# A change to a kernel

A Trainium2 kernel in Tile. Each change is traced through the code before it is run; then its result is given, and at the end why.

## The inputs

From the reference program:

~~~python
D_MODEL = 1024
BATCH = 1
SEQ = 2048
DEPTH = 1
DEC_BATCH = 1
DEC_SEQ = 64
PAST_LEN = 4096
CHUNK = 64
D_MIX = D_MODEL
D_DELTA = D_MIX // 2
D_POOL = D_MIX - D_DELTA
N_DHEADS = 4
HEAD_DIM = D_DELTA // N_DHEADS
D_QKV = 3 * D_DELTA
CONV_W = 4
POOL_WINDOWS = (2, 4, 8, 16)
N_POOL_GROUPS = len(POOL_WINDOWS)
POOL_GROUP = D_POOL // N_POOL_GROUPS
POOL_HIST = max(POOL_WINDOWS) - 1
D_IN = D_QKV + D_DELTA + 2 * N_DHEADS + D_POOL
D_FF = -(-8 * D_MODEL // (3 * 256)) * 256
EPS = 1e-6
kernel_name = "hybrid_gdn_pool_stream_step"
_drawn_inputs = setup_inputs
def setup_inputs(seed: int = 0) -> dict:
    key = jax.random.key(seed)
    ks = jax.random.split(key, 24)
    nrm = lambda k, shape, s: jax.random.normal(k, shape, jnp.float32) * s
    dt = jnp.exp(jax.random.uniform(ks[8], (DEPTH, N_DHEADS), jnp.float32, np.log(1e-3), np.log(0.1)))
    return {
        "x_prompt": nrm(ks[0], (BATCH, SEQ, D_MODEL), 1.0),
        "x_sample": nrm(ks[1], (DEC_BATCH, DEC_SEQ, D_MODEL), 1.0),
        "state_conv": nrm(ks[2], (DEPTH, DEC_BATCH, CONV_W - 1, D_QKV), 1.0),
        "state_delta": nrm(ks[3], (DEPTH, DEC_BATCH, N_DHEADS, HEAD_DIM, HEAD_DIM), 0.3),
        "state_pool": nrm(ks[4], (DEPTH, DEC_BATCH, POOL_HIST, D_POOL), 1.0),
        "norm1_w": 1.0 + nrm(ks[5], (DEPTH, D_MODEL), 0.05),
        "w_in": nrm(ks[6], (DEPTH, D_MODEL, D_IN), D_MODEL ** -0.5),
        "conv_w": nrm(ks[7], (DEPTH, CONV_W, D_QKV), CONV_W ** -0.5),
        "a_log": jnp.log(jax.random.uniform(ks[9], (DEPTH, N_DHEADS), jnp.float32, 1.0, 16.0)),
        "dt_bias": dt + jnp.log(-jnp.expm1(-dt)),
        "onorm_w": 1.0 + nrm(ks[10], (DEPTH, HEAD_DIM), 0.05),
        "pool_w": nrm(ks[11], (DEPTH, N_POOL_GROUPS, POOL_GROUP, POOL_GROUP), POOL_GROUP ** -0.5),
        "pool_scale": 1.0 + nrm(ks[12], (DEPTH, D_POOL), 0.1),
        "w_out": nrm(ks[13], (DEPTH, D_MIX, D_MODEL), D_MIX ** -0.5),
        "norm2_w": 1.0 + nrm(ks[14], (DEPTH, D_MODEL), 0.05),
        "w_gate": nrm(ks[15], (DEPTH, D_MODEL, D_FF), D_MODEL ** -0.5),
        "w_up": nrm(ks[16], (DEPTH, D_MODEL, D_FF), D_MODEL ** -0.5),
        "w_down": nrm(ks[17], (DEPTH, D_FF, D_MODEL), D_FF ** -0.5),
        "normf_w": 1.0 + nrm(ks[18], (D_MODEL,), 0.05),
    }
def setup_inputs(seed=0):
    import zlib
    import numpy as np
    out = dict(_drawn_inputs(seed))
    spreads = {}
    factors = {'onorm_w': 2.68}
    for name, (base, spread) in spreads.items():
        noise = np.random.default_rng([zlib.crc32(name.encode()), seed]).standard_normal(out[name].shape)
        drawn = base * np.exp(spread * noise) if base else spread * noise
        out[name] = __import__('jax').numpy.asarray(drawn.astype(out[name].dtype))
    for name, factor in factors.items():
        out[name] = (out[name] * factor).astype(out[name].dtype)
    return out
~~~

## The kernel

This version passes the check below. Parts that the changes do not touch are left out, as marked.

~~~python
from contextlib import ExitStack
import concourse.bass as bass
import concourse.tile as tile
from concourse import mybir
from concourse._compat import with_exitstack
F16 = mybir.dt.float16
BF16 = mybir.dt.bfloat16
F32 = mybir.dt.float32
F32R = mybir.dt.float32r
AF = mybir.ActivationFunctionType
ALU = mybir.AluOpType
PSUM = bass.MemoryType.PSUM
DRAM = bass.MemoryType.DRAM
P = 128
D = 1024
KT = D // P
SEQ = 2048
DEC = 64
NTOK = SEQ + DEC
C = 128
NF = 22
EPS = 1e-6
NH = 4
WIN = (2, 4, 8, 16)
HP = 15
PB = (512, 512, 512, 512)
NB = tuple(n + (DEC if j == 0 else 0) for j, n in enumerate(PB))
T0 = tuple(sum(NB[:j]) for j in range(len(NB)))
NBLK = len(PB)
MB = max(NB)
SO = PB[0] + 3
PSO = PB[0] + HP
NB2 = 3
TB2 = NTOK // NB2
N2 = TB2 // 2
YX = PB[0] + 3 + DEC
PX = PB[0] + 2 * HP + DEC
SUBS2 = ((0, N2), (N2, N2))
FGROUPS = (4, 4, 4, 4, 3, 3)
FW = ("11", "S2", "12", "S1", "S4", "S3", "22")
FH = ("11", "T2", "21", "T1", "22", "T3", "T4")
OUT_AFTER = 1
@with_exitstack
def hybrid_kernel(ctx, tc, a, o):
    nc = tc.nc
    act = nc.scalar.activation
    tt = nc.vector.tensor_tensor
    ts = nc.vector.tensor_scalar
    stt = nc.vector.scalar_tensor_tensor
    clock = {"pe": 0.0}
    chains = []
    def cost(n, dt):
        clock["pe"] += n * (1.67e-3 if dt == F32 else 0.427e-3) + 0.005
    def mm(out, lhsT, rhs, start, stop):
        nc.tensor.matmul(out, lhsT, rhs, start=start, stop=stop)
        n = 1
        for d in out.shape[1:]:
            n *= d
        cost(n, rhs.dtype)
    def transpose(out, in_, identity):
        nc.tensor.transpose(out, in_, identity)
        cost(out.shape[-1], F16)
    class Chain:
        def __init__(self, gen, after=0.0):
            self.gen, self.at, self.gate, self.done = gen, clock["pe"] + after, None, False
            chains.append(self)
        def step(self):
            try:
                r = next(self.gen)
            except StopIteration:
                self.done = True
                chains.remove(self)
                return
            if callable(r):
                self.gate, r = r, 0.0
            self.at = clock["pe"] + r
        def wait(self):
            drain(lambda: self.done)
        def runnable(self):
            if self.gate is not None and self.gate():
                self.gate = None
            return self.gate is None
    def pump():
        for c in list(chains):
            if c.runnable() and c.at <= clock["pe"]:
                c.step()
    def drain(until=lambda: False):
        while chains and not until():
            c = min((c for c in chains if c.runnable()), key=lambda c: c.at)
            if c.at > clock["pe"]:
                clock["lost"] = clock.get("lost", 0) + c.at - clock["pe"]
                clock["pe"] = c.at
            c.step()
    nc.scalar.preload_act_table_set("natural_log_exp_and_others")
    cpool = ctx.enter_context(tc.tile_pool(name="cpool", bufs=1))
    wpool = ctx.enter_context(tc.tile_pool(name="wpool", bufs=1))
    opool = ctx.enter_context(tc.tile_pool(name="opool", bufs=1))
    dpool = ctx.enter_context(tc.tile_pool(name="dpool", bufs=1, space=DRAM))
    pp1 = ExitStack()
    psp = pp1.enter_context(tc.tile_pool(name="psp", bufs=1, space=PSUM))
    psq = {}
    bp = ctx.enter_context(tc.tile_pool(name="bp", bufs=1))
    p1 = ExitStack()
    cp1 = p1.enter_context(tc.tile_pool(name="cp1", bufs=1))
    gp = p1.enter_context(tc.tile_pool(name="gp", bufs=1))
    x2d = dpool.tile([KT, P, NTOK], F32, tag="x2d", name="x2d")
    hpd = dpool.tile([NB2, 7, 4, P, N2], F32, tag="hpd", name="hpd")
    def psmm(name):
        if psq:
            return psg(name)
        return psp.tile([P, 512], F32, tag="mm", name=name, bufs=PSM)
    def psg(name):
        if psq:
            return psq["pool"].tile([P, 512], F32, tag="b", name=name, bufs=8)
        return psp.tile([P, 512], F32, tag="g", name=name, bufs=8 - PSM)
    x0 = [opool.tile([P, 4, NB[0]], F32, tag="op", name=f"x0_{i}", bufs=2) for i in range(2)]
    S0 = (0, NB[0] // 2), (NB[0] // 2, NB[0] // 2)
    for lo, n in S0:
        for i in range(2):
            nc.sync.dma_start(out=x0[i][:, :, lo : lo + n],
                              in_=a["xT"][4 * i : 4 * i + 4, :, lo : lo + n].rearrange("k p t -> p k t"))
    CW = a["consts"].shape[1]
    consts = cp1.tile([P, CW], F32, tag="consts", name="consts")
    ones = cpool.tile([P, P], F32, tag="ones", name="ones")
    nc.vector.memset(ones, 1.0)
    epsc = cpool.tile([P, 1], F32, tag="epsc", name="epsc")
    nc.vector.memset(epsc, EPS)
    onec = cpool.tile([P, 1], F32, tag="onec", name="onec")
    nc.vector.memset(onec, 1.0)
    qeps = cpool.tile([P, 1], F32, tag="qeps", name="qeps")
    nc.vector.memset(qeps, P * EPS * EPS)
    nw = cpool.tile([P, 3 * KT], F32, tag="nw", name="nw")
    nc.sync.dma_start(out=nw, in_=a["nw"])
    n1w, n2w, nfw = (nw[:, i * KT : (i + 1) * KT] for i in range(3))
    plan = []
    for j in range(NBLK):
        win = [("win", m) for m in range(21)]
        at = 5 + 4 * OUT_AFTER
        plan += win[:at] + ([("wout", m) for m in range(KT)] if j else []) + win[at:]
    plan += [("wout", m) for m in range(KT)] + [("wout3", 0)]
    groups, f0 = [], 0
    for G in FGROUPS:
        groups.append((f0, G))
        f0 += G
    order = []
    for b in range(NB2):
        for f in range(NF):
            order.append(("gu", b, f))
        for gi, (f0, G) in enumerate(groups):
            order.insert(order.index(("gu", b, f0 + G)) + 1 if gi < len(groups) - 2 else len(order), ("dn", b, gi))
    for op in order:
        if op[0] == "gu":
            plan.append(("gu", op[2]))
        else:
            plan += [("dn", m, *groups[op[2]]) for m in range(KT)]
    ready = []
    state = {"at": 0}
    wq = {}
    def wtiles(nm, second=False):
        pool, x = (wq["pool"], "2") if second else (wpool, "")
        at = state["at"]
        return (lambda: pool.tile([P, 512], F32, tag="wraw" + x, name=f"wr{nm}_{at}", bufs=3 if second else 4),
                lambda: pool.tile([P, 2, 512], F32R, tag="wsp" + x, name=f"ws{nm}_{at}", bufs=4))
    def wsplit(t, raw, n=512, eng=None):
        nc.scalar.copy(t[:, 0, :n], raw[:, :n])
        (eng or nc.vector).tensor_tensor(out=t[:, 1, :n], in0=raw[:, :n], in1=t[:, 0, :n].bitcast(F32), op=ALU.subtract)
    def prep():
        key = plan[state["at"]]
        state["at"] += 1
        if key[0] in ("win", "wout", "wout3"):
            parts = []
            for i in range(2):
                raw, t = (f() for f in wtiles(f"p{i}"))
                if key[0] == "wout3":
                    nc.sync.dma_start(out=raw.rearrange("p (m c) -> p m c", c=P),
                                      in_=a["wout"][4 * i : 4 * i + 4, :, 3 * P : 4 * P].rearrange("m p c -> p m c"))
                else:
                    nc.sync.dma_start(out=raw, in_=a[key[0]][key[1]][:, 512 * i : 512 * i + 512])
                wsplit(t, raw)
                parts.append(t)
        elif key[0] == "dn":
            _, m, f0, G = key
            raw, parts = (f() for f in wtiles("d", m % 2 == 0))
            nc.sync.dma_start(out=raw[:, : G * P], in_=a["wd"][m][:, f0 * P : (f0 + G) * P])
            wsplit(parts, raw, G * P, nc.gpsimd if m in DPOOL else nc.vector)
        else:
            parts = prep_strassen(key)
        ready.append((key, parts))
    def prep_strassen(key):
        q = {f"{i}{j}": a[nm][key[1]][:, (j - 1) * 512 : j * 512]
             for i, nm in ((1, "wg"), (2, "wu")) for j in (1, 2)}
        raw = {}
        for nm, src in (("11", "11"), ("S1", "21"), ("22", "22"), ("12", "12")):
            raw[nm] = wtiles(nm)[0]()
            nc.sync.dma_start(out=raw[nm], in_=q[src])
        for nm in ("S3", "S2", "S4"):
            raw[nm] = wtiles(nm, True)[0]()
        gt = nc.gpsimd.tensor_tensor
        gt(out=raw["S3"], in0=raw["11"], in1=raw["S1"], op=ALU.subtract)
        gt(out=raw["S1"], in0=raw["S1"], in1=raw["22"], op=ALU.add)
        gt(out=raw["S2"], in0=raw["S1"], in1=raw["11"], op=ALU.subtract)
        gt(out=raw["S4"], in0=raw["12"], in1=raw["S2"], op=ALU.subtract)
        t = {}
        for i, nm in enumerate(FW):
            t[nm] = wtiles(nm, i % 2 == 1)[1]()
            wsplit(t[nm], raw[nm], 512, nc.gpsimd if nm in WPOOL else nc.vector)
        return t
    def weights_ahead():
        while state["at"] < len(plan) and len(ready) < AHEAD + 1:
            if plan[state["at"]][0] in ("gu", "dn") and not wq:
                return
            prep()
    def weights(*key):
        weights_ahead()
        k, hl = ready.pop(0)
        assert k == key, (k, key)
        return hl
    def dense(ps, w, acts, lo, n, at=lambda k: (k // 4, k % 4)):
        for i, (k, t) in enumerate(acts):
            wp, c = at(k)
            ks = slice(c * P, (c + 1) * P)
            for q, (wi, ai) in enumerate(((0, 0), (0, 1), (1, 0))):
                mm(ps[:, :n], w[wp][:, wi, ks], t[:, ai, lo : lo + n],
                   start=(i == 0 and q == 0), stop=(i == len(acts) - 1 and q == 2))
            pump()
    def product(nm, w, acts):
        ps = psg(nm)[:, :N2]
        for i, t in enumerate(acts):
            ks = slice(i * P, (i + 1) * P)
            for q, (wi, ai) in enumerate(((0, 0), (0, 1), (1, 0))):
                mm(ps, w[:, wi, ks], t[:, ai, :], start=(i == 0 and q == 0), stop=(i == len(acts) - 1 and q == 2))
            pump()
        return ps
    def split(dst, sl, src):
        nc.scalar.copy(dst[:, 0, sl], src)
        tt(dst[:, 1, sl], src, dst[:, 0, sl].bitcast(F32), ALU.subtract)
    class Block:
        def __init__(self, j):
            self.j, self.t0, self.NB, self.PB = j, T0[j], NB[j], PB[j]
            self.dec = j == 0
            self.o = None
            self.nch = self.PB // C
            self.subs = S0 if self.dec else ((0, self.NB),)
            def segs(sample):
                if not self.dec:
                    return [(0, 0, self.PB, 0)]
                cut = S0[1][0]
                return [(0, 0, cut, 0), (1, 0, self.PB - cut, cut), (1, self.PB - cut, DEC, sample)]
# ... lines 249 to 251 left out
    def stream_x(src, nm, t0, width):
        def get(k, lo, n):
            t = wpool.tile([P, 512], F32, tag="xs", name=f"{nm}{k}_{t0 + lo}", bufs=4)
            nc.sync.dma_start(out=t[:, :n], in_=src[k, :, t0 + lo : t0 + lo + n])
            return t[:, :n]
        return get
    def rstd_pe(tag, r, src, subs, pool, ttag, tbufs):
        for lo, n in subs:
            rs = r[:, lo : lo + n]
            ps = psg(f"rp{tag}{lo}")
            for k in range(KT):
                sq = pool.tile([P, n], F32, tag=ttag, name=f"sq{k}{tag}{lo}", bufs=tbufs)
                act(sq[:, :n], src(k, lo, n), AF.Square)
                mm(ps[:, :n], ones, sq[:, :n], start=k == 0, stop=k == KT - 1)
            act(rs, ps[:, :n], AF.Ln, bias=epsc, scale=1.0 / D)
            act(rs, rs, AF.Exp, scale=-0.5)
            yield (lo, n)
    def rstd(tag, r, src, subs, pool, ttag, tbufs, eng):
        for lo, n in subs:
            rs = r[:, lo : lo + n]
            for k in range(KT):
                x = src(k, lo, n)
                if k == 0:
                    act(rs, x, AF.Square)
                else:
                    sq = pool.tile([P, n], F32, tag=ttag, name=f"sq{k}{tag}{lo}", bufs=tbufs)
                    act(sq[:, :n], x, AF.Square)
                    eng.tensor_tensor(out=rs, in0=rs, in1=sq[:, :n], op=ALU.add)
                yield LAT_STAT
            yield 3 * LAT_STAT
            ps = psg(f"rp{tag}{lo}")
            mm(ps[:, :n], ones, rs, start=True, stop=True)
            act(rs, ps[:, :n], AF.Ln, bias=epsc, scale=1.0 / D)
            act(rs, rs, AF.Exp, scale=-0.5)
    def run(gen):
        for _ in gen:
            pass
    from_x0 = lambda k, lo, n: x0[k // 4][:, k % 4, lo : lo + n]
    def norm_stats(B):
        B.r = cpool.tile([P, TB2], F32, tag="r", name=f"rn{B.j}")
        if B.j == 0:
            B.stats = rstd_pe("n1_0", B.r, from_x0, S0, gp, "ext", 4)
        else:
            Chain(rstd(f"n1_{B.j}", B.r, stream_x(a["xT"], "xa", B.t0, B.NB), [(0, B.NB)], gp, "ext", 4, nc.gpsimd))
    def norm_apply(B):
        hh = [bp.tile([P, 4, 2, MB], F32R, tag=f"h{i}", name=f"h{i}_{B.j}") for i in range(2)]
        B.h = [(k, hh[k // 4][:, k % 4]) for k in range(KT)]
        src = stream_x(a["xT"], "xb", B.t0, B.NB)
        for lo, n in B.stats if B.j == 0 else [(0, B.NB)]:
            for k in range(KT):
                t = from_x0(k, lo, n) if B.j == 0 else src(k, lo, n)
                stt(t, t, n1w[:, k : k + 1], B.r[:, lo : lo + n], ALU.mult, ALU.mult)
                split(B.h[k][1], slice(lo, lo + n), t)
    def project(B, m):
        w = weights("win", m)
        out = []
        for lo, n in B.subs:
            ps = psmm(f"pp{B.j}_{m}_{lo}")
            dense(ps, w, B.h, lo, n)
            out.append(ps)
        return out
    B = Block(0)
    norm_stats(B)
    norm_apply(B)
    weights_ahead()
    nc.sync.dma_start(out=consts, in_=a["consts"])
    names = {}
    at = 0
    for nm, w in CONSTS:
# ... lines 321 to 329 left out
    sphist = names["spool"].rearrange("p (m t) -> p m t", t=HP)
    Ss = names["sdelta"].rearrange("p (h v) -> p h v", v=P)
    coef = cp1.tile([64, 1], F32, tag="coef", name="coef")
    act(coef, alog, AF.Exp)
    ts(coef, coef, -1.0, None, ALU.mult)
    selp = cp1.tile([64, 4, 1], F32R, tag="selp", name="selp")
    nc.vector.tensor_copy(selp, names["sel"][:64].unsqueeze(2))
    seln = cp1.tile([64, 4, 1], F32R, tag="seln", name="seln")
    ts(seln, names["sel"][:64].unsqueeze(2), -1.0, None, ALU.mult)
    lm_f = gp.tile([P, 8, P], F32, tag="w2", name="lm_f", bufs=2)
    nc.sync.dma_start(out=lm_f, in_=a["lmask"])
    lmask = cp1.tile([P, 7, P], F16, tag="lmask", name="lmask")
    nc.vector.tensor_copy(lmask, lm_f[:, :7])
    negm = cp1.tile([P, P], BF16, tag="negm", name="negm")
    nc.vector.tensor_copy(negm, lm_f[:, 7])
    id16 = cp1.tile([P, P], F16, tag="id16", name="id16")
    nc.vector.tensor_copy(id16, ident)
    idbf = cp1.tile([P, P], BF16, tag="idbf", name="idbf")
    nc.vector.tensor_copy(idbf, ident)
    chist = cp1.tile([P, 12, 3], F32, tag="chist", name="chist")
    nc.vector.memset(chist, 0.0)
    phist = cp1.tile([P, 4, HP], F32, tag="phist", name="phist")
    nc.vector.memset(phist, 0.0)
    Sp = cp1.tile([P, NH, P], F32, tag="Sp", name="Sp")
    nc.vector.memset(Sp, 0.0)
    def bc(t, nch, n):
        return t.unsqueeze(1).to_broadcast([t.shape[0], nch, n])
    class Gdn:
        def __init__(self, tag, B, h, Yqk, Yvz, off, n, nch, c0, S, otok):
            self.tag, self.B, self.h, self.Yqk, self.Yvz = tag, B, h, Yqk, Yvz
            self.off, self.n, self.nch, self.c0, self.S, self.otok = off, n, nch, c0, S, otok
            self.small = "s" if n < C else ""
            self.prior, self.done, self.front_done = None, False, False
            self.W = n * nch
        def gt(self, shape, dt, t, bufs=1, n=""):
            return gp.tile(shape, dt, tag=t + self.small, name=f"{t}{n}_{self.tag}", bufs=2 if t == "osq" else 1 if self.small else bufs)
        def big(self, dt, t, bufs=1, n=""):
            return self.gt([P, 1, DEC] if self.small else [P, 4, C], dt, t, bufs, n)
        def three(self, ps):
            return ps[: self.n, : self.W].rearrange("p (c n) -> p c n", n=self.n)
        def front(self):
            tag, h, n, nch, off, W, c0, B = self.tag, self.h, self.n, self.nch, self.off, self.W, self.c0, self.B
            Yqk, gt, big, three = self.Yqk, self.gt, self.big, self.three
            EC, Ghl = B.EC, B.Ghl
            sl = slice(off, off + W)
            cs = slice(0, nch)
            ksq = gt([P, 2, DEC] if self.small else [P, 2, YX], F32, "w2", 2)
            act(ksq[:, 0, :W], Yqk[:, 1, sl], AF.Square)
            yield 1.5
            kn = self.kn = gt([P, 3, 4], F32, "kn", 3)
# ... lines 380 to 390 left out
            EG = big(F32, "T32", n="g")
            act(EG[:, cs], gb[:, :W].rearrange("p (c n) -> p c n", n=n), AF.Exp)
            EL = self.EL = gt([P, 4, 1], F32, "EL", 3)
# ... lines 394 to 404 left out
            U = big(F32, "Gst")
# ... lines 406 to 419 left out
            T = V = None
            nlev = n.bit_length() - 1
            for l in range(nlev):
# ... lines 423 to 448 left out
                T, V = Tn, Vn
                yield LAT_TV
            F = big(F32, "F")
# ... lines 452 to 457 left out
            X = V
            for i in range(2):
# ... lines 460 to 466 left out
                X = Xn
# ... lines 468 to 519 left out
        def all(self):
            yield from self.front()
            self.front_done = True
            if self.prior is not None:
                yield lambda: self.prior.done
            yield from self.seq()
            self.done = True
    def rows(B):
        j, YW, nch = B.j, B.YW, B.nch
        Ghl = B.Ghl = gp.tile([64, SO + P], F32R, tag="Ghl", name=f"Ghl{j}", bufs=2)
        EC = B.EC = gp.tile([P, 5, 12], F32, tag="EC", name=f"EC{j}", bufs=2)
        xr = gp.tile([64, YX], F32, tag="w2", name=f"xr{j}", bufs=2)
        er = gp.tile([64, YX], F32, tag="w2", name=f"er{j}", bufs=2)
# ... lines 533 to 541 left out
        Rt = gp.tile([96, YX], F32, tag="w2", name=f"Rt{j}", bufs=2)
        nc.gpsimd.memset(Rt[64:96], 0.0)
        ts(Rt[:64, :YW], er[:, :YW], coef, None, ALU.mult)
        chunks = [(c * C, C) for c in range(nch)] + ([(SO, DEC)] if B.dec else [])
        for lo, n in chunks:
            nc.vector.tensor_tensor_scan(Rt[0:4, lo : lo + n], ones[0:4, :n], Rt[0:4, lo : lo + n], 0.0,
                                         ALU.mult, ALU.add)
        for c, (lo, n) in enumerate(chunks):
            ts(Rt[64:68, lo : lo + n], Rt[0:4, lo : lo + n], Rt[0:4, lo + n - 1 : lo + n], -1.0,
# ... lines 551 to 555 left out
        if B.dec:
            act(EC[:DEC, nch, :], pc[:DEC, 12 * nch : 12 * nch + 12], AF.Exp)
            nc.vector.memset(Ghl.bitcast(F32), 0.0)
        nc.vector.tensor_copy(Ghl[0:32, :YW], Rt[0:32, :YW])
        tt(Ghl[32:64, :YW], Rt[0:32, :YW], Ghl[0:32, :YW].bitcast(F32), ALU.subtract)
    def head_project(B, h):
        j, YW = B.j, B.YW
        if len(heads) > 1:
            drain(lambda: all(g.done for g in heads[-2]))
        Yqk = gp.tile([P, 2, YX], F32, tag="Yqk", name=f"Yqk{j}_{h}", bufs=2)
        Yvz = gp.tile([P, 2, YX], F32, tag="Yvz", name=f"Yvz{j}_{h}", bufs=2)
        Yi = [Yqk[:, 0], Yqk[:, 1], Yvz[:, 0], Yvz[:, 1]]
        if B.dec:
            nc.gpsimd.memset(Yi[3][:, B.PB : SO], 0.0)
        for i in range(3):
            m = 4 * i + h
            ext = gp.tile([P, PX], F32, tag="ext", name=f"ext{j}_{m}", bufs=4)
            nc.gpsimd.tensor_copy(ext[:, 0:3], chist[:, m, :])
            if B.dec:
                nc.gpsimd.tensor_copy(ext[:, SO : SO + 3], schist[:, m, :])
            pp = project(B, 1 + 4 * h + i)
            for p, b, n, dst in B.segs:
                nc.scalar.copy(ext[:, 3 + dst : 3 + dst + n], pp[p][:, b : b + n])
            nc.gpsimd.tensor_copy(chist[:, m, :], ext[:, B.PB : B.PB + 3])
            if B.dec:
                nc.sync.dma_start(out=o["csamp"][m], in_=ext[:, SO + DEC : SO + DEC + 3])
            ts(Yi[i][:, :YW], ext[:, 0:YW], convw[:, m, 0:1], None, ALU.mult)
            for t in range(1, 4):
                stt(Yi[i][:, :YW], ext[:, t : t + YW], convw[:, m, t : t + 1], Yi[i][:, :YW], ALU.mult, ALU.add)
        pp = project(B, 4 + 4 * h)
        for p, b, n, dst in B.segs:
            nc.scalar.copy(Yi[3][:, dst : dst + n], pp[p][:, b : b + n])
        for nm, Yt in (("a", Yqk), ("b", Yvz)):
            E = gp.tile([P, 2, YX], F32, tag="w2", name=f"E{nm}{B.j}_{h}", bufs=2)
            act(E[:, :, :YW], Yt[:, :, :YW], AF.Exp, scale=-1.0)
            act(E[:, :, :YW], E[:, :, :YW], AF.Ln, bias=onec)
            act(E[:, :, :YW], E[:, :, :YW], AF.Exp, scale=-1.0)
            tt(Yt[:, :, :YW], Yt[:, :, :YW], E[:, :, :YW], ALU.mult)
        out = [Gdn(f"p{j}_{h}", B, h, Yqk, Yvz, 0, C, B.nch, 0, Sp, 0)]
        if B.dec:
            out.append(Gdn(f"s{j}_{h}", B, h, Yqk, Yvz, SO, DEC, 1, B.nch, Ss, B.PB))
        return out
    def pool_group(B, g, pp):
        j, PW, win = B.j, B.PW, WIN[g]
        pe = gp.tile([P, PX], F32, tag="ext", name=f"pe{j}_{g}", bufs=4)
        nc.gpsimd.tensor_copy(pe[:, 0:HP], phist[:, g, :])
        if B.dec:
            nc.gpsimd.tensor_copy(pe[:, PSO : PSO + HP], sphist[:, g, :])
        for p, b, n, dst in B.psegs:
            nc.scalar.copy(pe[:, HP + dst : HP + dst + n], pp[p][:, b : b + n])
        nc.gpsimd.tensor_copy(phist[:, g, :], pe[:, B.PB : B.PB + HP])
        if B.dec:
            nc.sync.dma_start(out=o["psamp"][g], in_=pe[:, PSO + DEC : PSO + DEC + HP])
        cur, step = pe, 1
        while step < win:
            nx = gp.tile([P, PX], F32, tag="pw", name=f"pw{j}_{g}_{step}", bufs=2)
            lo = 2 * step - 1
            nc.gpsimd.tensor_tensor(out=nx[:, lo:PW], in0=cur[:, lo:PW], in1=cur[:, lo - step : PW - step],
                                    op=ALU.add)
            cur, step = nx, 2 * step
        dd = gp.tile([P, PX], F32, tag="pw", name=f"pd{j}_{g}", bufs=2)
        stt(dd[:, HP:PW], cur[:, HP:PW], 1.0 / win, pe[:, HP:PW], ALU.mult, ALU.subtract)
        if j == 0:
            tt(dd[:, HP : HP + 16], cur[:, HP : HP + 16], pcnt[:, g, :], ALU.mult)
            tt(dd[:, HP : HP + 16], dd[:, HP : HP + 16], pe[:, HP : HP + 16], ALU.subtract)
        yield 8.0
        yield lambda: B.o is not None
        for s0, sn, dst in [(0, B.PB, 0)] + ([(B.PB, DEC, PSO)] if B.dec else []):
            ps = psg(f"pq{j}_{g}_{s0}")
            mm(ps[:, :sn], poolw[:, g, :], dd[:, HP + dst : HP + dst + sn], start=True, stop=True)
            ot = B.o[4 + g]
            act(ot[:, 0, s0 : s0 + sn], ps[:, :sn], AF.Copy, scale=psc[:, g : g + 1])
            stt(ot[:, 1, s0 : s0 + sn], ps[:, :sn], psc[:, g : g + 1],
                ot[:, 0, s0 : s0 + sn].bitcast(F32), ALU.mult, ALU.subtract)
    def new_o(B):
        four = [opool.tile([P, 4, 2, MB], F32R, tag="op", name=f"op{k}_{B.j}", bufs=2) for k in range(2)]
        B.o = [four[k // 4][:, k % 4] for k in range(KT)]
    def out_proj(B):
        src = stream_x(a["xT"], "xc", B.t0, B.NB)
        for m in range(KT):
            w = weights("wout", m)
            for lo, n in B.subs:
                x = src(m, lo, n)
                ps = psmm(f"pz{B.j}_{m}_{lo}")
                dense(ps, w, list(enumerate(B.o)), lo, n)
                tt(x, ps[:, :n], x, ALU.add)
                nc.sync.dma_start(out=x2d[m, :, B.t0 + lo : B.t0 + lo + n], in_=x)
    def stats2(b, pool, tag, tbufs):
        r = cpool.tile([P, TB2], F32, tag="r", name=f"r{b}")
        src = stream_x(x2d, f"xd{b}_", TB2 * b, TB2)
        yield from rstd(f"n2_{b}", r, src, SUBS2, pool, tag, tbufs, nc.gpsimd)
        yield 2.0
        gt = nc.gpsimd.tensor_tensor
        def put(nm, k, t):
            nc.sync.dma_start(out=hpd[b, FH.index(nm), k], in_=t)
        def get(k, i):
            t = src(k, N2 * i, N2)
            stt(t, t, n2w[:, k : k + 1], r[:, N2 * i : N2 * i + N2], ALU.mult, ALU.mult)
            return t
        def new(nm, k):
            return wpool.tile([P, 512], F32, tag="xs", name=f"x{nm}{k}_{b}", bufs=4)[:, :N2]
        for k in range(4):
            b12, b22 = get(k, 1), get(k + 4, 1)
            yield LAT_APPLY
            t3 = new("t3", k)
            gt(out=t3, in0=b22, in1=b12, op=ALU.subtract)
            put("T3", k, t3)
            b11 = get(k, 0)
            put("11", k, b11)
            yield LAT_APPLY
            gt(out=b12, in0=b12, in1=b11, op=ALU.subtract)
            put("T1", k, b12)
            put("22", k, b22)
            yield LAT_APPLY
            t2 = new("t2", k)
            gt(out=t2, in0=b22, in1=b12, op=ALU.subtract)
            put("T2", k, t2)
            b21 = get(k + 4, 0)
            put("21", k, b21)
            yield LAT_APPLY
            t4 = new("t4", k)
            gt(out=t4, in0=b21, in1=t2, op=ALU.subtract)
            put("T4", k, t4)
            yield LAT_APPLY
# ... lines 680 to 682 left out
    for j in range(NBLK):
        rows(B)
        nxt = Block(j + 1) if j + 1 < NBLK else None
        B.heads = []
        if prev is None:
            new_o(B)
        for h in range(NH):
            heads.append(head_project(B, h))
            for g in heads[-1]:
                g.prior, last[g.small] = last[g.small], g
                B.heads.append(g)
                Chain(g.all(), LAT_SILU)
            if h == OUT_AFTER and prev is not None:
                drain(lambda: all(g.done for g in prev.heads) and all(c.done for c in prev.pools))
                out_proj(prev)
                new_o(B)
            if h == 1 and nxt is not None:
                norm_stats(nxt)
            if h == 1 and nxt is None:
                stats0 = Chain(stats2(0, gp, "ext", 4))
        B.pools = []
        for g in range(4):
            pp = project(B, 17 + g)
            B.pools.append(Chain(pool_group(B, g, pp)))
        if nxt is not None:
            norm_apply(nxt)
        prev, B = B, (nxt if nxt is not None else B)
    hq = {}
    def load_h(b, names):
        for nm in names:
            for k in range(4):
                t = hq[nm][k]
                raw = wpool.tile([P, 512], F32, tag="xs", name=f"xh{nm}{k}_{b}", bufs=4)[:, :N2]
                nc.sync.dma_start(out=raw, in_=hpd[b, FH.index(nm), k])
                nc.scalar.copy(t[:, 0], raw)
                (nc.gpsimd if k in HPOOL else nc.vector).tensor_tensor(
                    out=t[:, 1], in0=raw, in1=t[:, 0].bitcast(F32), op=ALU.subtract)
                yield LAT_LOAD
    stats0.wait()
    hA = [bp.tile([P, 6, 2, N2], F32R, tag=f"h{i}", name=f"hA{i}") for i in range(2)]
    for i in range(12):
        hq.setdefault(FH[i // 4], []).append(hA[i // 6][:, i % 6])
    Chain(load_h(0, FH[:3]))
    drain(lambda: all(g.done for g in B.heads[:3]) and all(c.done for c in B.pools))
    Ya = gp.tile([P, 2, YX], F32, tag="Yqk", name="part_a", bufs=2)
    Yb = gp.tile([P, 2, YX], F32, tag="Yvz", name="part_b", bufs=2)
    part = [Ya[:, 0], Ya[:, 1], Yb[:, 0], Yb[:, 1]]
    part += [gp.tile([P, PX], F32, tag="ext", name=f"part{m}", bufs=4) for m in range(4)]
    first = [(k, B.o[k]) for k in (4, 5, 6, 7, 0, 1, 2)]
    src = stream_x(a["xT"], "xc", B.t0, B.NB)
    for m in range(KT):
        x = src(m, 0, B.NB)
        w = weights("wout", m)
        ps = psmm(f"pz{B.j}_{m}")
        dense(ps, w, first, 0, B.NB)
        tt(part[m][:, : B.NB], ps[:, : B.NB], x, ALU.add)
    drain()
    w = weights("wout3", 0)
    for m in range(KT):
        ps = psmm(f"py{B.j}_{m}")
        dense(ps, w, [(m, B.o[3])], 0, B.NB)
        tt(part[m][:, : B.NB], ps[:, : B.NB], part[m][:, : B.NB], ALU.add)
        nc.sync.dma_start(out=x2d[m, :, B.t0 : B.t0 + B.NB], in_=part[m][:, : B.NB])
    nc.sync.dma_start(out=o["cprompt"].rearrange("m p t -> p m t"), in_=chist)
    nc.sync.dma_start(out=o["pprompt"].rearrange("m p t -> p m t"), in_=phist)
    nc.sync.dma_start(out=o["dprompt"].rearrange("h k v -> k h v"), in_=Sp)
    nc.sync.dma_start(out=o["dsamp"].rearrange("h k v -> k h v"), in_=Ss)
    p1.close()
    pp1.close()
    f2 = ctx.enter_context(tc.tile_pool(name="f2", bufs=1))
    wq["pool"] = f2
    psq["pool"] = ctx.enter_context(tc.tile_pool(name="psq", bufs=1, space=PSUM))
    for nm in FH[3:]:
        t = f2.tile([P, 4, 2, N2], F32R, tag=f"h{nm}", name=f"hB{nm}")
        hq[nm] = [t[:, k] for k in range(4)]
    Chain(load_h(0, FH[3:]))
    weights_ahead()
    def new_y(b):
        ys = [f2.tile([P, 2, N2], F32, tag=f"y{m}", name=f"y{m}_{b}") for m in range(KT)]
        for m, y in enumerate(ys):
            nc.sync.dma_start(out=y, in_=x2d[m, :, b * TB2 : (b + 1) * TB2].rearrange("p (s n) -> p s n", n=N2))
        return ys
    def final_norm(b, ys):
        at = lambda k, i: ys[k][:, i]
        for i in range(2):
            rf = cpool.tile([P, TB2], F32, tag="r", name=f"rf{b}_{i}")
            src = lambda k, lo, n: at(k, i)
            if b == NB2 - 1:
                run(rstd_pe(f"nf{b}_{i}_", rf, src, [(0, N2)], f2, "t", TB))
            else:
                yield from rstd(f"nf{b}_{i}_", rf, src, [(0, N2)], f2, "t", TB, nc.gpsimd)
            for k in range(KT):
                stt(at(k, i), at(k, i), nfw[:, k : k + 1], rf[:, :N2], ALU.mult, ALU.mult)
                lo = b * TB2 + i * N2
                nc.sync.dma_start(out=o["yT"][k, :, lo : lo + N2], in_=at(k, i))
                yield LAT_STAT
    def tmp(nm):
        return f2.tile([P, N2], F32, tag="t", name=nm, bufs=TB)
    def gate_up(b, f):
        w = weights("gu", f)
        tag = f"{b}_{f}"
        ht = h3t[f % 6]
        def prod(nw, nh):
            return product(f"p{nw}_{tag}", w[nw], hq[nh])
        def sigmoid(e, x):
            act(e, x, AF.Exp, scale=-1.0)
            act(e, e, AF.Ln, bias=onec)
            act(e, e, AF.Exp, scale=-1.0)
        def finish(i, e, g, u):
            sl = slice(i * N2, (i + 1) * N2)
            tt(e, e, g, ALU.mult)
            tt(e, e, u, ALU.mult)
            split(ht, sl, e)
        p1 = prod("11", "11")
        nc.scalar.copy(g1 := tmp(f"g1_{tag}"), p1)
        p6 = prod("S2", "T2")
        tt(u2 := tmp(f"u2_{tag}"), p6, g1, ALU.add)
        p2 = prod("12", "21")
        tt(g1, p2, g1, ALU.add)
        sigmoid(e1 := tmp(f"e1_{tag}"), g1)
        p5 = prod("S1", "T1")
        tt(g2 := tmp(f"g2_{tag}"), p5, u2, ALU.add)
        p3 = prod("S4", "22")
        q = g2
        tt(g2 := tmp(f"g3_{tag}"), p3, q, ALU.add)
        sigmoid(e2 := tmp(f"e2_{tag}"), g2)
        p7 = prod("S3", "T3")
        tt(q, p7, q, ALU.add)
        tt(u2, p7, u2, ALU.add)
        finish(1, e2, g2, q)
        p4 = prod("22", "T4")
        tt(u2, p4, u2, ALU.add)
        finish(0, e1, g1, u2)
        return ht
    def down(b, gi, h3, ys):
        f0, G = groups[gi]
        for m in range(KT):
            w = weights("dn", m, f0, G)
            for i in range(2):
                ps = psmm(f"d{b}_{gi}_{m}_{i}")
                dense(ps, [w], list(enumerate(h3)), i * N2, N2, lambda k: (0, k))
                y = ys[m][:, i]
                tt(y, y, ps[:, :N2], ALU.add)
    six = [opool.tile([P, 3, 2, TB2], F32R, tag="op", name=f"h3_{i}", bufs=2) for i in range(2)]
    h3t = [six[i // 3][:, i % 3] for i in range(6)]
    h3, ys = {}, None
    for op in order:
        b = op[1]
        if op[0] == "gu":
            f = op[2]
            if f == 0:
                drain()
            if f == 1:
                ys = new_y(b)
            if f == 2 and b + 1 < NB2:
                Chain(stats2(b + 1, f2, "t", TB))
            h3[f] = gate_up(b, f)
            if f == NF - 1 and b + 1 < NB2:
                Chain(load_h(b + 1, FH))
        else:
            f0, G = groups[op[2]]
            down(b, op[2], [h3.pop(f0 + i) for i in range(G)], ys)
            if op[2] == len(groups) - 1:
                Chain(final_norm(b, ys))
    drain()
TCKW = {}
AHEAD = 3
PSM = 2
LAT_A = 1.4
LAT_D = 1.3
LAT_F = 1.5
LAT_TV = 2.0
LAT_G = 4.0
LAT_SILU = 7.0
LAT_STAT = 1.0
LAT_APPLY = 1.2
TB = 8
WQ = 3
WPOOL = ()
DPOOL = ()
HPOOL = (1, 3)
LAT_LOAD = 0.6
CONSTS = (("ident", 128), ("convw", 48), ("onw", 1), ("psc", 4), ("pcnt", 64), ("poolw", 512), ("sgn", 1),
          ("dtb", 1), ("alog", 1), ("sel12", 12), ("sel", 4), ("sconv", 36), ("spool", 60), ("sdelta", 512))
def _layout(inp):
    import numpy as np
    g = {k: np.asarray(v) for k, v in inp.items()}
    f32 = np.float32
    r = {}
    xp, xs = g["x_prompt"][0], g["x_sample"][0]
    xa = np.concatenate([xp[: PB[0]], xs, xp[PB[0] :]], axis=0)
    r["xT"] = xa.T.reshape(KT, P, NTOK)
    col = lambda w: w.reshape(-1, P).T
    r["nw"] = np.concatenate([col(g["norm1_w"][0]), col(g["norm2_w"][0]), col(g["normf_w"])], axis=1)
    w = g["w_in"][0]
    def tiles(w):
        K, M = w.shape
        return w.reshape(K // P, P, M // P, P).transpose(2, 1, 0, 3).reshape(M // P, P, K)
    ab = np.zeros((D, P), f32)
    ab[:, 0:4] = w[:, 2048:2052]
    ab[:, 32:36] = w[:, 2052:2056]
    cols = [ab]
    for h in range(NH):
        for i in range(4):
# ... lines 887 to 930 left out
_OUTS = {
    "yT": (KT, P, NTOK),
    "cprompt": (12, P, 3), "dprompt": (4, P, P), "pprompt": (4, P, HP),
    "csamp": (12, P, 3), "dsamp": (4, P, P), "psamp": (4, P, HP),
}
def kernel(**inputs):
    import numpy as np
    import concourse.bacc as bacc
    from concourse.bass_utils import run_bass_kernel_spmd as run
    nc = bacc.Bacc("TRN2", target_bir_lowering=False, num_devices=1)
    lay = _layout(inputs)
    arrays, a, o = {}, {}, {}
    for name, v in lay.items():
        arrays[f"in_{name}_dram"] = v
        a[name] = nc.dram_tensor(f"in_{name}_dram", v.shape, mybir.dt.from_np(v.dtype), kind="ExternalInput").ap()
    for name, shape in _OUTS.items():
        o[name] = nc.dram_tensor(f"out_{name}_dram", shape, F32, kind="ExternalOutput").ap()
# ... lines 948 to 952 left out
    yp = np.ascontiguousarray(np.concatenate([ya[: PB[0]], ya[PB[0] + DEC :]], axis=0))[None]
    ys = np.ascontiguousarray(ya[PB[0] : PB[0] + DEC])[None]
    rows = lambda t, n: np.ascontiguousarray(t.transpose(2, 0, 1).reshape(n, -1))[None, None]
    return (yp, ys, rows(got["cprompt"], 3), got["dprompt"][None, None], rows(got["pprompt"], HP),
            rows(got["csamp"], 3), got["dsamp"][None, None], rows(got["psamp"], HP))
~~~

## The check

Each version is built for the chip and then run in the instruction-level simulator with its race detector on. The run must end, and the outputs must be finite and agree with the reference within bounds. A version can fail by a data race, a semaphore race, a deadlock, NaN or inf, wrong values, a read of memory that it has not written, or a refusal by the build. The simulator fills memory that was never written with NaN and refuses most reads of bytes that still belong to an earlier tile. Tile gives a tile its slot at its first write; tiles of one tag take their slots in the order in which the code first writes them, while other ready work may be reordered; a deadlock over slots is found when the kernel is built.

## Change 1, to the kernel above

~~~diff
--- before.py
+++ after.py
@@ -76,6 +76,9 @@
             self.at = clock["pe"] + r
         def wait(self):
             drain(lambda: self.done)
+        def finish(self):
+            while not self.done:
+                self.step()
         def runnable(self):
             if self.gate is not None and self.gate():
                 self.gate = None
@@ -755,7 +758,8 @@
     for nm in FH[3:]:
         t = f2.tile([P, 4, 2, N2], F32R, tag=f"h{nm}", name=f"hB{nm}")
         hq[nm] = [t[:, k] for k in range(4)]
-    Chain(load_h(0, FH[3:]))
+    drain()
+    fill = Chain(load_h(0, FH[3:]))
     weights_ahead()
     def new_y(b):
         ys = [f2.tile([P, 2, N2], F32, tag=f"y{m}", name=f"y{m}_{b}") for m in range(KT)]
@@ -831,14 +835,14 @@
         if op[0] == "gu":
             f = op[2]
             if f == 0:
-                drain()
+                fill.finish()
             if f == 1:
                 ys = new_y(b)
             if f == 2 and b + 1 < NB2:
                 Chain(stats2(b + 1, f2, "t", TB))
             h3[f] = gate_up(b, f)
             if f == NF - 1 and b + 1 < NB2:
-                Chain(load_h(b + 1, FH))
+                fill = Chain(load_h(b + 1, FH))
         else:
             f0, G = groups[op[2]]
             down(b, op[2], [h3.pop(f0 + i) for i in range(G)], ys)
~~~

### Trace

1. Hunks in order.
 - `Chain.finish` is added: it steps one chain until it is done, with no clock advance and no other chain stepped.
 - `drain()` goes before `fill = Chain(load_h(0, FH[3:]))`; this touches xs tiles, the `h*` tiles and `hpd`.
 - `drain()` at `f == 0` becomes `fill.finish()`, so other chains may live on. Tags: `t` (8 bufs), `r` (1), `y{m}` (1), `xs` (4).
 - `fill = Chain(load_h(b + 1, FH))` rebinds the handle.

2. First block. Is anything skipped? The earlier `drain()` empties the chain list, so only `fill` exists at gu(0,0). `fill.finish()` runs all 16 of its steps before the first product reads `hq`. `load_h` yields numbers only, so ignoring gates costs nothing. Closed.

3. Later loads. NF-1 is followed by dn 4 and dn 5, each with 8·2·3 = 48 pumps; `load_h` has 28 steps. Whatever is left is completed by `finish()`, so every `hq` byte is traced before gu(b+1,0). `stats2(b+1)` starts at f = 2 and has about 20 gate_ups to write `hpd`. Closed.

4. What did the old `drain()` also finish? `Chain(final_norm(b, ys))` is created after dn 5, just before gu(b+1,0). It now runs from the pumps. N2 = 352, so one mm costs 352·0.000427 + 0.005 = 0.155 and a pump comes every 0.466. A gate_up has 7·4 = 28 pumps. `yield LAT_STAT` (1.0) takes 3 pumps; 3.0 takes 7.

5. Timeline of final_norm(0) inside block 1, by pump number. Half 0: statistics k = 0..7 at pumps 1, 4, ..., 22; the 3.0 yield at 25; apply k = 0..7 at 32, ..., 53. Half 1 begins at pump 56, the last of gu(1,1): `rf0_1` takes tag `r`. Its sq1..sq7 fall at 59, 62, ..., 77, and its applies at 87..106.

6. Does `new_y(1)` at f = 1 overwrite the old y? `final_norm` keeps its own `ys`. The new tiles of tag `y{m}` have one slot, and their DMA must wait for the release of the old tile, which depends on all its accessors, including later-traced ones. The first use of new y is dn 0 after gu 4 (pump 140), past 106. No overwrite; the DMA simply waits.

7. Tag `r`. At f = 2, `Chain(stats2(2, f2, "t", TB))` starts and its first step runs at pump 57: `act(rs, x, AF.Square)` into tile `r2`. The single `r` slot belongs to `rf0_1`, whose last accessor is the apply at 106. So `r2` cannot be written until final_norm's half 1 has completed.

8. Do both then compete for tag `t`? stats2's sq1 is written at pump 60, then at 63, 66, 69, 72, 75, 78. Each is read by `eng.tensor_tensor(out=rs, in0=rs, in1=sq...)`, which needs `r2`. Hence each holds its `t` slot until `rf0_1` is released.

9. gu(1,2) meanwhile takes `t` tiles: g1 after pump 60, u2 after 64, e1 after 68, g2 after 72. After stats2's sq5 (pump 72) the holders are sq1..sq5 plus g1, u2, e1: 8 of TB = 8. final_norm's sq1..sq5 (59..71) can have been consumed, since `rf0_1` is live.

10. Can g1, u2 or e1 free itself before g2 gets a slot? g1 and e1 are read in `finish(0, e1, g1, u2)`, which needs u2 updated by p7 and p4. The update `tt(u2, p7, u2, ALU.add)` must follow the read in `tt(g2..., p5, u2, ALU.add)`, and that writes g2. So none is released. g2 waits for a slot; sq1..sq5 wait for `r2`; `r2` waits for `rf0_1`; `rf0_1` needs final_norm's sq6 and sq7 (pumps 74, 77), which come after g2 in the order of tag `t`. The cycle is closed.

11. Does it hang on one pump of timing? Should `r2` precede `rf0_1`, then final_norm's squares would be stuck holding `t` slots until stats2 ended, and stats2 itself needs 14 squares of the same tag. The cycle only changes sides. Reordering other ready work cannot help, since tiles of one tag are first written in code order.

12. Data orders otherwise remain tracked, and shapes and engines are unchanged. The forecast is a slot deadlock over tags `r` and `t`, found at build, in block 1 around gu 2; no race or wrong value can precede it.

Verdict before the run: it deadlocks (chance of passing: 5 in 100).

### Result

The version deadlocked.

~~~text
DeadlockException: Deadlock detected!
Tile y0_1_17646 (needed by I-17654, InstDMACopy from kernel.py::767) is waiting for a slot of tag 'y0' of pool 'f2' (bufs=1); all of that tag's slots are held by y0_0_12408.
Tile y1_1_17647 (needed by I-17655, InstDMACopy from kernel.py::767) is waiting for a slot of tag 'y1' of pool 'f2' (bufs=1); all of that tag's slots are held by y1_0_12409.
Tile y2_1_17648 (needed by I-17656, InstDMACopy from kernel.py::767) is waiting for a slot of tag 'y2' of pool 'f2' (bufs=1); all of that tag's slots are held by y2_0_12410.
Tile y3_1_17649 (needed by I-17657, InstDMACopy from kernel.py::767) is waiting for a slot of tag 'y3' of pool 'f2' (bufs=1); all of that tag's slots are held by y3_0_12411.
Tile y4_1_17650 (needed by I-17658, InstDMACopy from kernel.py::767) is waiting for a slot of tag 'y4' of pool 'f2' (bufs=1); all of that tag's slots are held by y4_0_12412.
Tile y5_1_17651 (needed by I-17659, InstDMACopy from kernel.py::767) is waiting for a slot of tag 'y5' of pool 'f2' (bufs=1); all of that tag's slots are held by y5_0_12413.
Tile y6_1_17652 (needed by I-17660, InstDMACopy from kernel.py::767) is waiting for a slot of tag 'y6' of pool 'f2' (bufs=1); all of that tag's slots are held by y6_0_12414.
Tile y7_1_17653 (needed by I-17661, InstDMACopy from kernel.py::767) is waiting for a slot of tag 'y7' of pool 'f2' (bufs=1); all of that tag's slots are held by y7_0_12415.
Tile r2_17848 (needed by I-17851, InstActivation from kernel.py::278) is waiting for a slot of tag 'r' of pool 'cpool' (bufs=1); all of that tag's slots are held by rf0_1_17832.
Tile sq6nf0_1_0_17958 (needed by I-17959, InstActivation from kernel.py::281) is waiting for a slot of tag 't' of pool 'f2' (bufs=8); all of that tag's slots are held by e1_1_2_17919, g2_1_2_17949, sq1n2_20_17866, sq2n2_20_17886, sq3n2_20_17906, sq4n2_20_17929, sq5n2_20_17946, u2_1_2_17892.
[cut]
~~~

## Trying a fix

Steps 7, 8 and 10 found it: `r2` waits for `rf0_1`, sq1 to sq5 of stats2 wait for `r2`, and final_norm's `sq6nf0_1_0` heads tag `t`. Step 10 errs on g1: `tt(e, e, g, ALU.mult)` frees it, so g2 holds the eighth slot. The message is cut.

~~~diff
--- before.py
+++ after.py
@@ -840,5 +840,7 @@
                 ys = new_y(b)
             if f == 2 and b + 1 < NB2:
-                Chain(stats2(b + 1, f2, "t", TB))
+                stats = Chain(stats2(b + 1, f2, "t", TB))
+                if b:
+                    stats.gate = lambda: norm.done
             h3[f] = gate_up(b, f)
             if f == NF - 1 and b + 1 < NB2:
@@ -848,5 +850,5 @@
             down(b, op[2], [h3.pop(f0 + i) for i in range(G)], ys)
             if op[2] == len(groups) - 1:
-                Chain(final_norm(b, ys))
+                norm = Chain(final_norm(b, ys))
     drain()
 TCKW = {}
~~~

With the gate, every user of `rf0_1` is traced before stats2's first square, so no `t` slot waits on a later square of final_norm, which still overlaps block 1. The y tiles then free themselves before dn 0 needs them. stats2 moves to about pump 111 and needs some 127 pumps of the block's 616 in gate_ups, so `hpd` is complete before its load. The remaining risk is an unseen slot order between final_norm's squares and gate_up's six temporaries. Chance of passing: 88 in 100.

The patched version passed the check.

The run confirms that gating `stats2` on `norm.done` removes the deadlock, though the patched version was not run on a chip. The patch cures the fault for the check, giving up only the overlap of `stats2` with `final_norm`. The forecast's "some 127 pumps" assumes that left-out lines 680 to 682 add no step. No printed line makes `load_h(b + 1, FH)` wait for `stats2`; pump counts alone keep that order.

## Why change 1 failed

The deciding rule is in the pool calls and the allocation order: `r` has one slot, `t` has eight, and tiles of one tag get slots in the order in which the code first writes them. Before the change, `drain()` at `f == 0` ended `final_norm` before the next `stats2` began.

On a chip. The build stops while the instructions are being ordered, so no program exists and nothing reaches a chip.

The trace in hindsight. Steps 7 and 8 and the end of step 10 decided it: `r2` behind `rf0_1`, stats2's squares holding five of the eight `t` slots, and `rf0_1` behind final_norm's sq6, which needs a `t` slot. The pump order agrees with the message's tile numbers.

Step 10 is partly false. "g2 waits for a slot": g2 is a holder. "none is released": g1 is not among the eight holders. Step 9's eight, with g1, is thus not the final set. g2 keeps its slot because the `g3` tile computed from it comes after `sq6nf0_1_0` in the order of tag `t`. With g2 in a slot, the reason that step 10 gives for u2 and e1 fails too, since their last uses need p7 and p4. The message lists both as holders, but the part shown does not say what keeps them.

The result settles the doubt of step 11 about pump timing for this order; the swapped order was not run. The patched version keeps `final_norm` alive into the next block, so that overlap by itself does not deadlock.

To carry over. When a full drain is replaced by finishing one chain, list every other chain it used to end. For each pair that can now overlap, check whether one holds slots of a shared tag while waiting for a slot that the other holds, and whether the other needs a slot of the shared tag before it can release that one. Count the slots that the main code holds in the shared tag as well.
